# A change to a kernel

A Trainium2 kernel in raw Bass. Each change is traced through the code before it is run; then its result is given, and at the end why.

## The inputs

From the reference program:

~~~python
D_MODEL = 1024
BATCH = 1
SEQ = 256
DEPTH = 1
RET_HEADS = 4
RET_V_DIM = D_MODEL // 2 // RET_HEADS
RET_QK_DIM = RET_V_DIM // 2
RET_CHUNK = 128
ATT_HEAD_DIM = 64
ATT_HEADS = D_MODEL // 2 // ATT_HEAD_DIM
DILATED_CONFIGS = ((128, 1), (512, 4), (2048, 16))
N_EXPERTS = 16
EC_CAPACITY_FACTOR = 2
D_FF_EXPERT = 2048
RET_QK_W = RET_HEADS * RET_QK_DIM
RET_V_W = RET_HEADS * RET_V_DIM
ATT_W = ATT_HEADS * ATT_HEAD_DIM
MIX_WIDTH = RET_V_W + ATT_W
IN_PROJ_WIDTH = 2 * RET_QK_W + 2 * RET_V_W + 3 * ATT_W
RMS_EPS = 1e-6
GN_EPS = 1e-5
MASK_VALUE = -1e30
DEPTH_2 = 2
P_DIM = 256
D_FF = 2816
ML_HEADS = 4
ML_QK_DIM = 64
ML_V_DIM = 128
ML_CHUNK = 64
SW_Q_HEADS = 8
SW_KV_HEADS = 2
SW_HEAD_DIM = 64
WINDOW = 128
REL_BUCKETS = 32
REL_MAX_DIST = 128
EPS = 1e-6
ML_QK_W = ML_HEADS * ML_QK_DIM
ML_V_W = ML_HEADS * ML_V_DIM
SW_Q_W = SW_Q_HEADS * SW_HEAD_DIM
SW_KV_W = SW_KV_HEADS * SW_HEAD_DIM
_drawn_inputs = setup_inputs
def setup_inputs(seed=0):
    out = dict(first_inputs(seed))
    for name, value in second_inputs(seed + 1).items():
        if name != "x":
            out[name + "_2"] = value
    return out
def setup_inputs(seed=0):
    import zlib
    import numpy as np
    out = dict(_drawn_inputs(seed))
    spreads = {}
    factors = {'g_pre_mix': 3.146,
     'g_post_ffn': 8.0,
     'b_igate_2': 200.0,
     'ml_out_norm_2': 3.366,
     'q_norm_2': 8.0,
     'k_norm_2': 8.0,
     'sinks_2': 198.662,
     'ple_norm_2': 52.507,
     'rel_bias_2': 2.764,
     'ffn2_norm_2': 3.596}
    for name, (base, spread) in spreads.items():
        noise = np.random.default_rng([zlib.crc32(name.encode()), seed]).standard_normal(out[name].shape)
        drawn = base * np.exp(spread * noise) if base else spread * noise
        out[name] = __import__('jax').numpy.asarray(drawn.astype(out[name].dtype))
    for name, factor in factors.items():
        out[name] = (out[name] * factor).astype(out[name].dtype)
    return out
~~~

## The kernel

This version passes the check below. Parts that the changes do not touch are left out, as marked.

~~~python
import numpy as np
import concourse.bass as bass
from concourse import mybir
from contextlib import ExitStack
F32 = mybir.dt.float32
ROUNDED = mybir.dt.float32r
ALU = mybir.AluOpType
ACT = mybir.ActivationFunctionType
AX = mybir.AxisListType
P = 128
D = 1024
TOK = 256
NT = TOK // P
KT = D // P
# ... lines 15 to 17 left out
NE, CAP, FE = 16, 32, 2048
# ... lines 19 to 25 left out
HALF = D // 2
R = 6
SLOT = 2048
ADA_WIDTH = 4 * 512
ADA_SLOTS = 6 * D // ADA_WIDTH * KT
IN_PIECES = [("ak", 2048), ("aq", 1536), ("av", 2560), ("rqk", 0), ("rv", 512), ("rg", 1024)]
ADA_AFTER = {("rqk", 0): 2, ("rqk", 1): 2, ("rv", 0): 2, ("rv", 1): 10}
POS_IN, POS_ADA, _pos = {}, list(range(KT)), KT
for _name, _ in IN_PIECES:
    for _half in range(2):
        POS_IN[_name, _half] = _pos
        _pos += 1
        POS_ADA += range(_pos, _pos + ADA_AFTER.get((_name, _half), 0))
        _pos += ADA_AFTER.get((_name, _half), 0)
# ... lines 40 to 45 stand in the diff
GROUP_SLOTS = GROUP * EXPERT_SLOTS
MOE_SLOTS = NE * EXPERT_SLOTS
FFN_STEP = 256
FFN_STEPS = DFF // FFN_STEP
FFN_SUBS = 2 * FFN_STEPS
# ... lines 51 to 53 left out
UNIT = 1024
UNIT_BUFFERS = 4
# ... lines 56 to 58 left out
OFF_FFN1 = 0
# ... lines 60 to 62 left out
OFF_WO = OFF_WB + 2
OFF_FFN2 = OFF_WO + 4
OFF_PLE = OFF_FFN2 + FFN_SLOTS
LAYER_SLOTS = OFF_PLE + 4
LAYER_UNITS = 2 * LAYER_SLOTS
# ... lines 68 to 105 left out
def turned_turn(name, l=0):
    return l * 5 + ("ffn1", "mix", "mixed", "ffn2", "ple").index(name)
# ... lines 108 to 116 left out
class InOrder:
# ... lines 118 to 123 left out
    def wait_ge(self, signal, value):
        self.settle()
        self.program.wait_ge(signal, value)
    def run(self, instruction, *args, **kwargs):
        self.settle()
        self.open = True
        return instruction(*args, **kwargs)
# ... lines 131 to 135 left out
def build(nc, a, const, skew, mod_rows, out):
    ctx = ExitStack()
    with ctx:
        S = Signals(nc, ctx)
# ... lines 140 to 143 left out
        ring = sb("ring", [P, R, SLOT])
        shared_at = nc.sbuf_base
        moe_ring = sb("moe_ring", [P, 3, BIG_SLOT])
        units = nc.alloc_sbuf_tensor_at("units", [P, 2, UNIT_BUFFERS, UNIT], ROUNDED, offset=shared_at)
        hT_split = nc.alloc_sbuf_tensor_at("hT_split", [P, 2, KT, TOK], ROUNDED, offset=shared_at + 8 * UNIT_BUFFERS * UNIT)
# ... lines 149 to 156 left out
        hT = sb("hT", [P, KT, TOK])
# ... lines 158 to 176 left out
        PS = ctx.enter_context(nc.psum_tensor("PS", [P, 8, 512], F32))
# ... lines 178 to 198 left out
        def slot(pos, *dims):
            n = int(np.prod(dims))
# ... lines 201 to 217 stand in the diff
        moe_start = 5 * D
        g_post, g_pre_f, g_post_f = (wide[:, i, :] for i in (1, 2, 3))
# ... lines 220 to 222 left out
        g_pre, shift_m, scale_m = small[:, 56:64], small[:, 64:72], small[:, 72:80]
# ... lines 224 to 232 left out
        rg = first.take(NT, HALF)
# ... lines 234 to 269 left out
        ffn = Region(0)
# ... lines 271 to 302 left out
        def stage_units(off, slots, first=0, last=None):
            return range(2 * off + first, 2 * (off + slots) if last is None else 2 * off + last)
        def gate_up_weights(pos, c, part):
            return slot(pos + 3 * (c // 2) + part, KT, FFN_STEP)[:, :, (c % 2) * P:(c % 2 + 1) * P]
        def down_weights(pos, c):
            return slot(pos + 3 * (c // 2) + 2, 2, D)[:, c % 2, :]
        def unit(part, u, *dims):
# ... lines 310 to 315 stand in the diff
        block = ctx.enter_context(nc.Block())
        FILLS = LAYER_SLOTS // R
        @block.sync
        def _(sp):
            def fill(pos, src, before=0):
# ... lines 321 to 327 stand in the diff
                dst = slot(pos, *src.shape[1:])
                sp.dma_start(dst, src).then_inc(S[f"slot{pos % R}_full"], 16)
            w_ada = a["w_ada"][0].rearrange("(p k) n -> p k n", k=KT)
            w_in = a["w_in"][0].rearrange("(k p) n -> p k n", k=KT)
            w_out = a["w_out"][0].rearrange("(k p) n -> p k n", k=KT)
            def constant(name, dst, signal):
                at, n = CONST_AT[name]
                sp.dma_start(dst, const[0:dst.shape[0], at:at + n]).then_inc(S[signal], 16)
            def small_fills(name):
                if name == "ak":
# ... lines 338 to 340 left out
                    sp.wait_ge(S["relb_masked"], 1)
                    sp.dma_start(relb[0:BUCKETS, :], a["rel_bias_2"]).then_inc(S["relb_full"], 16)
                    constant("dist", dist, "const_full")
                    constant("ln_count", ln_count, "const_full")
                elif name == "aq":
# ... lines 346 to 348 left out
                    sp.dma_start(cst[:, P:NKEPT], const[:, P:NKEPT]).then_inc(S["const_full"], 16)
                elif name == "av":
                    for i, gain in enumerate(("g_post_mix", "g_pre_ffn", "g_post_ffn")):
                        sp.dma_start(wide[:, i + 1, :], a[gain][0].partition_broadcast(P)).then_inc(S["late_full"], 16)
# ... lines 353 to 357 left out
            for name, col in IN_PIECES:
                for half in range(2):
                    fill(POS_IN[name, half], w_in[:, 4 * half:4 * half + 4, col:col + 512])
                    for _ in range(ADA_AFTER.get((name, half), 0)):
                        ada_fill(i)
# ... lines 363 to 374 stand in the diff
                sp.wait_ge(S["big_used"], before + (i + 1))
                sp.dma_start(big(i, *src.shape[1:]), src).then_inc(S[f"big{i % BIG}_full"], 16)
            with sp.Fori(0, NQ) as q:
                for r in range(GROUP):
                    at = r * EXPERT_SLOTS
                    for part, w in enumerate(("w_gate_e", "w_up_e")):
# ... lines 381 to 386 left out
            with sp.Fori(0, LAYERS) as l:
                def layer_constants():
                    sp.wait_ge(S["skew_written"], 16)
                    sp.dma_start(band, bass.AP(skew.tensor, P, [[3 * P - 1, P], [3 * P * P, SW_H], [1, TOK]])).then_inc(
                        S["band_full"], 16)
                    sp.dma_start(p_("ffn1"), a["ffn1_norm_2"][1 - l].rearrange("(p k) -> p k", k=KT)).then_inc(
# ... lines 393 to 396 left out
                    for name, src in (("b_i", "b_igate_2"), ("b_f", "b_fgate_2")):
                        sp.dma_start(p_(name)[0:ML_H, :], a[src][l].rearrange("(h o) -> h o", o=1)).then_inc(
                            S["par_full"], 16)
                    sp.dma_start(p_("ml_gain"), a["ml_out_norm_2"][l].rearrange("h d -> (h d)").partition_broadcast(P)).then_inc(
# ... lines 401 to 405 left out
                def ffn(pos, wi, wo, beside=None):
                    wi_l = a[wi][l].rearrange("(p k) n -> p k n", k=KT)
                    def step(i, at, before):
                        for part in range(2):
                            fill(at + part, wi_l[:, :, bass.ds(i * FFN_STEP + part * DFF, FFN_STEP)], before)
                        fill(at + 2, a[wo][l, bass.ds(i * FFN_STEP, FFN_STEP), :].rearrange(
                            "(u p) n -> p u n", u=2), before)
                    with sp.Fori(0, FFN_PAIRS) as b:
                        for i in range(2):
                            step(b * 2 + i, pos + 3 * i, l * LAYER_SLOTS + b * R)
                    if beside is not None:
                        beside()
                    step(FFN_STEPS - 1, pos + 3 * (FFN_STEPS - 1), l * LAYER_SLOTS)
# ... lines 419 to 442 left out
        def _(pool):
# ... lines 444 to 490 left out
        def _(program):
# ... lines 492 to 502 left out
            for i, name in enumerate(("ret_decay_fwd", "ret_decay_bwd")):
                program.dma_start(lgt[:, 4 * i:4 * i + 4], row(a[name][0])).then_inc(S["decay_full"], 16)
            def square_sum(src, t, into, unread, scale=1.0 / 32):
                activation(unread, src, ACT.Square, scale=scale, accum_out=into[:, t:t + 1]).then_inc(
# ... lines 507 to 512 stand in the diff
            for t in range(NT):
                square_sum(x[:, t, :], t, ms, hn[:, t, :])
            act.wait_ge(S["row_roots"], norm_turn("pre0"))
            activation(hn[:, 0, :], x[:, 0, :], ACT.Copy, scale=ms[:, 0:1]).then_inc(S["xn"], 1)
# ... lines 517 to 530 stand in the diff
            activation(rep, PS[0:SW_H, 6, 0:3 * P], ACT.Copy).then_inc(S["rep_copied"], 1)
# ... lines 532 to 537 stand in the diff
                    last = activation(scores[:, h % 2, t * TOK:(t + 1) * TOK], scores[:, h % 2, t * TOK:(t + 1) * TOK],
                                        ACT.Exp, bias=att_stat[:, 0, h, t:t + 1],
                                        accum_out=att_stat[:, 1, h, t:t + 1])
                last.then_inc(S["att_p"], 1)
            def att_copy(h):
# ... lines 543 to 545 left out
                activation(scores[:, 2 + h % 2, :], PS[:, 6, :], ACT.Copy).then_inc(S["att_pT"], 1)
            def gate_tanh(t):
# ... lines 548 to 573 stand in the diff
                square_sum(x[:, t, :], t, ms, unread(t))
            for t in range(NT):
                act.wait_ge(S["first_T"], t + 5)
                activation(hT[:, 0:4, t * P:(t + 1) * P], PS[:, 4 + 2 * t, :].rearrange("p (k n) -> p k n", k=4),
                           ACT.Copy).then_inc(S["first_hT"], 1)
                activation(hn_split[:, 0, t, :], hn[:, t, :], ACT.Copy).then_inc(S["hn_hi"], 1)
# ... lines 580 to 585 left out
            for k in range(0, KT, 2):
                act.wait_ge(S["gathered"], k + 1)
                activation(xeT[:, k, :], PS[:, k, :], ACT.Copy).then_inc(S["xeT"], 1)
            act.wait_ge(S["gathered"], KT + 1)
            activation(GT.rearrange("p q n -> p (q n)"), two_banks(4), ACT.Copy).then_inc(S["GT"], 1)
            program.dma_start(p_("ffn1"), a["ffn1_norm_2"][0].rearrange("(p k) -> p k", k=KT)).then_inc(
                S["gain_full"], 16)
            for q in act.loop(NQ):
                for r in range(GROUP):
                    before = BIG + q * GROUP_SLOTS + r * EXPERT_SLOTS
                    act.wait_ge(S["big_used"], before + KT // 2)
                    activation(e_tanh, PS[:, 2, :], ACT.Tanh, scale=0.5).then_inc(S["e_tanh"], 1)
                    act.wait_ge(S["e_tr"], q * GROUP + r + 1)
                    activation(e_hT.rearrange("p s n -> p (s n)"), PS[:, 4, :], ACT.Copy).then_inc(S["e_hT"], 1)
# ... lines 600 to 632 left out
            def norm_T_hi(name, l):
                for k in range(KT):
                    if k < 4:
                        act.wait_ge(S["turned"], 4 * turned_turn(name, l) + (k + 1))
                    else:
                        act.wait_ge(S["hT"], KT * split_turn(name, l) + (k - 3))
                    activation(hT_split[:, 0, k, :], PS[:, turned_bank(name) + k % 4, (k // 4) * TOK:(k // 4) * TOK + TOK],
                               ACT.Copy, scale=1.0 if name == "mixed" else p_(name)[:, k:k + 1]).then_inc(S["hT_hi"], 1)
            def ffn_tanh(off, hidden, base, fills):
                def sub(c, hidden, base, fills):
# ... lines 643 to 646 left out
                    if c + 1 < FFN_SUBS:
                        down_hi(off, c + 1, base, fills)
                down_hi(off, 0, base, fills)
                for b in act.loop(FFN_PAIRS):
                    for c in range(4):
                        sub(c, hidden + b * 4, base + b * 12, fills + b * 16)
# ... lines 653 to 659 stand in the diff
                norm("ffn1", "x_layer", (NT * l + 1, NT * l + 2), l)
                gate_up_hi(OFF_FFN1, 1, before, layer_fills)
                ffn_tanh(OFF_FFN1, l * 2 * FFN_SUBS, before, layer_fills)
# ... lines 663 to 665 left out
                def piece_done(j):
                    act.wait_ge(S["unit_used"], before + 2 * (OFF_Z + 2 * j + 2))
# ... lines 668 to 670 left out
                activation(up_first, two_banks(4), ACT.Copy).then_inc(S["up_copied"], 1)
# ... lines 672 to 769 left out
        def _(program):
            V = nc.vector
            dve = InOrder(V, program)
            tt = lambda *args, **kwargs: dve.run(V.tensor_tensor, *args, **kwargs)
            ts = lambda *args, **kwargs: dve.run(V.tensor_scalar, *args, **kwargs)
# ... lines 775 to 782 left out
            ts(c_wide, wide_of(silu_c, 32), 0.5, None, ALU.mult).then_inc(S["c_wide"], 1)
            dve.wait_ge(S["row_roots"], norm_turn("pre1"))
            ts(hn[:, 1, :], x[:, 1, :], ms[:, 1:2], None, ALU.mult).then_inc(S["xn"], 1)
            dve.wait_ge(S["decay_full"], 32)
            ts(lg_m, lgt, 0.0, None, ALU.min)
            stt(lg_a, lg_m, -2.0, lgt, ALU.mult, ALU.add).then_inc(S["lg_abs"], 1)
            def ada_row(chunk, bias):
                dve.wait_ge(S["ada_done"], chunk + 1)
                tt(ada_rows[chunk], PS[:, 7, :], bias, ALU.add).then_inc(S["ada_row"], 1)
            dve.wait_ge(S["pre_full"], 80)
            ada_row(0, b_rows)
            dve.wait_ge(S["first_T"], 2)
            ada_col = PS[:, 6, :].rearrange("p (j g q) -> p g j q", j=4, g=4)
            by_k = lambda v: v.rearrange("p (g j) -> p g j", g=2)
            dve.run(V.tensor_copy, by_k(shift_m), ada_col[:, 0:2, :, 0])
# ... lines 798 to 807 stand in the diff
            for h in range(RET_H):
                backward = early[:, 0:NT * TOK]
# ... lines 810 to 819 stand in the diff
                stt(att_bias.rearrange("p a b -> p (a b)"), dist, -slope, ln_count, ALU.mult, ALU.add)
                dve.wait_ge(S["att_s"], h + 1)
                if h >= 2:
                    dve.wait_ge(S["att_t"], h - 1)
                s_h = scores[:, h % 2, :].rearrange("p (t n) -> p t n", t=NT)
                stt(s_h, PS[:, 4 + h % 2, :].rearrange("p (t n) -> p t n", t=NT), DH ** -0.5, att_bias,
                    ALU.mult, ALU.add)
                dve.run(V.tensor_reduce, att_stat[:, 0, h, :], s_h, AX.X, ALU.max, negate=True).then_inc(S["att_scores"], 1)
            def ret_weight(h):
# ... lines 829 to 837 stand in the diff
                    PS[:, 0:2, :].rearrange("p b n -> p (b n)")).then_inc(S["in_copied"], 1)
            ada_row(1, b_late[:, 0, :])
            att_scores(6)
            dve.wait_ge(S["decay"], RET_H)
            ret_weight(0)
            ret_weight(1)
            att_scores(7)
            ret_weight(2)
            ret_weight(3)
            ada_row(2, b_late[:, 1, :])
            dve.wait_ge(S["ret_y"], 1)
            ret_out = PS[:, 0:2, :].rearrange("p t (h d) -> p t h d", h=RET_H)
            by_head = lambda v: v.rearrange("p (t h) -> p t h", t=NT)
            dve.run(V.reduce_sum, by_head(head_mean[:, :]), ret_out, AX.X)
            ts(head_mean[:, :], head_mean[:, :], -1.0 / RET_DV, None, ALU.mult)
            yc = heads(hn[:, :, 0:HALF], RET_H)
            tt(yc, ret_out, wide_of(by_head(head_mean[:, :]), RET_DV), ALU.add).then_inc(S["gn_read"], 1)
            stt(heads(hn[:, :, HALF:D], RET_H), yc, 1.0 / RET_DV, yc, ALU.mult, ALU.mult)
            dve.run(V.reduce_sum, by_head(head_ms[:, :]), heads(hn[:, :, HALF:D], RET_H), AX.X).then_inc(S["var_ret"], 1)
            dve.wait_ge(S["head_roots"], 1)
            tt(yc, yc, wide_of(by_head(head_ms[:, :]), RET_DV), ALU.mult)
            def gated_y(t):
                dve.wait_ge(S["rg_tanh"], t + 1)
                stt(rg[:, t, :], rg_tanh[:, t, :], 1.0, PS[:, 4 + t, :], ALU.add, ALU.mult)
                stt(hn[:, t, 0:HALF], hn[:, t, 0:HALF], 0.5, rg[:, t, :], ALU.mult, ALU.mult).then_inc(S["y_rows"], 1)
            gated_y(0)
            dve.wait_ge(S["att_p"], ATT_H)
            dve.run(V.reciprocal, att_stat[:, 2, :, :], att_stat[:, 1, :, :])
# ... lines 866 to 880 stand in the diff
                dve.wait_ge(S["row_roots"], norm_turn(f"post{t}"))
                stt(x[:, t, :], hn[:, t, :], ms_post[:, t:t + 1], x[:, t, :], ALU.mult, ALU.add).then_inc(S["x_mid"], 1)
                tt(hn[:, t, :], x[:, t, :], mod[:, 4, :], ALU.mult)
                dve.wait_ge(S["row_roots"], norm_turn(f"moe{t}"))
                stt(hn[:, t, :], hn[:, t, :], ms[:, t:t + 1], mod[:, 3, :], ALU.mult, ALU.add).then_inc(S["h_moe"], 1)
# ... lines 886 to 892 left out
            for t in range(NT):
                dve.wait_ge(S["first_T"], t + 5)
                dve.run(V.tensor_copy, hT[:, 4:8, t * P:(t + 1) * P],
                        PS[:, 5 + 2 * t, :].rearrange("p (k n) -> p k n", k=4)).then_inc(S["first_hT"], 1)
# ... lines 897 to 905 left out
            tt(aff, aff, wide_of(rt_stat[:, 2, :], NE), ALU.mult).then_inc(S["selected"], 1)
# ... lines 907 to 963 left out
            def ffn_hidden(off, hidden, base):
                def sub(c, hidden, base):
# ... lines 966 to 968 left out
                    dve.wait_ge(S["unit_used"], base + (2 * off + gate_unit(c) + 2))
                    tt(act_, PS[:, c % 4, 0:TOK], root_row, ALU.mult).then_inc(S["f_gate"], 1)
# ... lines 971 to 976 left out
                    tt(hid_split[:, 1, c % 2, :], act_, hid_split[:, 0, c % 2, :].bitcast(F32),
                       ALU.subtract).then_inc(S["f_hid"], 1)
# ... lines 979 to 983 left out
                for c in range(4 * FFN_PAIRS, FFN_SUBS):
                    sub(c, hidden, base)
            def add_rows(name, scale, signal, l, off):
                bank = 0 if name == "mixed" else 4
                for t in range(NT):
# ... lines 989 to 1000 stand in the diff
                split_rest(2 * OFF_FFN1 + 1, gate_up_weights(POS_LAYER + OFF_FFN1, 0, 1), before)
                gate_up_rest(OFF_FFN1, 1, before)
                row_of_roots(3 * l + 1)
                ffn_hidden(OFF_FFN1, l * 2 * FFN_SUBS, before)
# ... lines 1005 to 1007 left out
                def used_to(off):
                    dve.wait_ge(S["unit_used"], before + 2 * off)
                piece_rest(0, 0, 2)
                dve.wait_ge(S["row_roots"], scaled_turn("ffn1", l))
# ... lines 1012 to 1190 left out
                for n in range(2):
                    dve.wait_ge(S["ple_up"], 2 * NT * l + 3 + n)
                    part = slice(512 * n, 512 * n + 512)
# ... lines 1194 to 1197 left out
        def _(pe):
            mm = nc.tensor.matmul
            def full(pos, fills=0):
                pe.wait_ge(S[f"slot{pos % R}_full"], fills + 16 * (pos // R + 1))
            def transpose_rows(name, src, need, l, bank=4, alone=tuple(range(KT))):
                def turn(ks, t):
# ... lines 1204 to 1219 left out
            hT_tile = lambda k, t: hT[:, k, t * P:(t + 1) * P]
            pe.wait_ge(S["c_wide"], 1)
            def ada_product(i):
# ... lines 1223 to 1228 left out
                last.then_inc(S["slot_used"], 1)
            def ada_products(first, n):
                for i in range(first, first + n):
# ... lines 1232 to 1234 left out
                    if i % KT == KT - 1:
                        pe.drain().then_inc(S["ada_done"], 1)
# ... lines 1237 to 1244 left out
            last.then_inc(S["first_T"], 1)
            ada_products(4, 4)
            pe.wait_ge(S["pre_full"], 80)
            nc.tensor.transpose(PS[:, 5, 0:KT], g_pre_rows, ident[0:KT, 0:KT])
            pe.wait_ge(S["ada_row"], 1)
# ... lines 1250 to 1275 stand in the diff
            for half in range(2):
                in_columns("ak", 4, half)
            piece_end()
            pe.wait_ge(S["relb_full"], 32)
            mm(PS[0:SW_H, 6, 0:3 * P], relb[:, :], bucket[0:BUCKETS + 1, :], start=True, stop=True).then_inc(S["rep"], 1)
            for half in range(2):
# ... lines 1282 to 1321 left out
            for h in range(ATT_H):
# ... lines 1323 to 1352 left out
                elif h == 6:
                    pe.wait_ge(S["ret_w"], RET_H)
                    for t in range(NT):
                        for g in range(RET_H):
                            for st in range(NT):
# ... lines 1358 to 1369 stand in the diff
            pe.wait_ge(S["att_pT"], ATT_H)
            pe.wait_ge(S["y_rows"], 2)
            for k in range(4, KT):
                for t in range(NT):
# ... lines 1374 to 1386 stand in the diff
            pe.wait_ge(S["y_rows"], 3)
            for k in range(4):
# ... lines 1389 to 1398 stand in the diff
                    last = nc.tensor.transpose(PS[:, 4 + 2 * t + k // 4, (k % 4) * P:(k % 4 + 1) * P], hn[:, t, k:D:KT], ident)
                last.then_inc(S["first_T"], 1)
# ... lines 1401 to 1407 stand in the diff
            last.then_inc(S["logits"], 1)
# ... lines 1409 to 1436 left out
            with pe.Fori(0, NQ) as q:
# ... lines 1438 to 1440 left out
                for r in range(GROUP):
# ... lines 1442 to 1465 left out
                    for j in range(4):
# ... lines 1467 to 1474 left out
                        last.then_inc(S["big_used"], 1)
                pe.wait_ge(S["GT_group"], q + 1)
                pe.wait_ge(S["y_copied"], (q + 1) * GROUP)
                for t in range(NT):
                    for n in range(2):
                        last = mm(PS[:, 6 * t + n, :], GT_group[:, t * P:(t + 1) * P], Y[:, 512 * n:512 * n + 512],
                                  start=False, stop=False, skip_group_check=True)
                    last.then_inc(S["combined" if t == 1 else "combined_first"], 1)
            with pe.Fori(0, LAYERS) as l:
                layer_fills = l * (LAYER_SLOTS // R * 16)
                def split_mm(out, lhs, rhs, start, stop, **flags):
                    passes = [mm(out, lhs[i], rhs[j], start=start and i + j == 0, stop=stop and i == 1, **flags)
# ... lines 1487 to 1493 stand in the diff
                        take(u)
                        for kk in range(per_unit):
                            k = first_k + n * per_unit + kk
                            if turn is not None:
                                pe.wait_ge(S["hT"], KT * turn + (k + 1))
                            w = [unit(i, u, per_unit, width)[:, kk, :] for i in range(2)]
                            for m, (out_, lhs, rhs) in enumerate(outs(w, k)):
                                flags = {} if by_bank == 1 else {"skip_group_check": True}
                                first, last = split_mm(out_, lhs, rhs, start=(k == 0 and m % by_bank == 0),
                                                       stop=(k == n_k - 1), **flags)
                                if u % 2 == 1 and kk + m == 0:
                                    first.then_inc(S["slot_used"], 1)
                        last.then_inc(S["unit_used"], 1)
# ... lines 1507 to 1513 left out
                def tile_rows(us, ks, t, n_k, bank, lhs, turn=None):
                    for k, u in zip(ks, us):
                        if t == 0:
                            take(u)
                            if turn is not None:
                                pe.wait_ge(S["hT"], KT * turn + (k + 1))
# ... lines 1520 to 1533 left out
                def ffn(off, hidden, base, turn, name):
                    def up(c, base, turn=None):
                        for part in range(2):
                            n = 2 * off + gate_unit(c) + part
                            pe.wait_ge(S["unit_split"], base + (n + 1))
                            for k in range(KT):
                                if turn is not None and part == 0:
                                    pe.wait_ge(S["hT"], KT * turn + (k + 1))
                                first, last = split_mm(PS[:, c % 4, part * TOK:(part + 1) * TOK],
                                                       [unit(i, n, KT, P)[:, k, :] for i in range(2)],
                                                       [hT_split[:, i, k, :] for i in range(2)],
                                                       start=(k == 0), stop=(k == KT - 1))
                                if k == 0 and c % 2 == 1:
                                    first.then_inc(S["slot_used"], 1)
                            last.then_inc(S["unit_used"], 1)
                    def down(c, hidden, base):
                        n = 2 * off + down_unit(c)
                        pe.wait_ge(S["f_hid"], hidden + (c + 1))
                        pe.wait_ge(S["unit_split"], base + (n + 1))
                        for t in range(NT):
                            for half in range(2):
                                first, last = split_mm(
                                    PS[:, 4 + 2 * t + half, :],
                                    [hid_split[:, i, c % 2, t * P:(t + 1) * P] for i in range(2)],
                                    [unit(i, n)[:, 512 * half:512 * half + 512] for i in range(2)],
                                    start=False, stop=False, skip_group_check=True)
                                if t + half == 0 and c % 2 == 1:
                                    first.then_inc(S["slot_used"], 1)
                            if t == 0 and c == FFN_SUBS - 1:
                                last.then_inc(S["rows_done"], 1)
                        last.then_inc(S["unit_used"], 1)
                    up(0, base, turn)
                    row_of_roots(name, l)
                    for b in range(4):
                        mm(PS[:, 4 + b, 0:2], zeros[0:1, 0:P], zeros[0:1, 0:2], start=True, stop=False,
                           skip_group_check=True)
                    with pe.Fori(0, FFN_PAIRS) as b:
                        for c in range(4):
                            up(c + 1, base + b * 12)
                            down(c, hidden + b * 4, base + b * 12)
                    for c in range(4 * FFN_PAIRS, FFN_SUBS):
                        if c + 1 < FFN_SUBS:
# ... lines 1576 to 1582 stand in the diff
                        for j in range(2):
                            last = mm(PS[:, bank + n, :], pT[:, j, t * P:(t + 1) * P],
# ... lines 1585 to 1740 left out
                tile_rows(wb, range(4), 0, 4, 6, hT_rows).then_inc(S["rows_done"], 1)
                tile_rows(wb, range(4), 1, 4, 0, hT_rows)
# ... lines 1743 to 1749 stand in the diff
_INS = [
    "x", "c", "w_ada", "b_ada", "g_pre_mix", "g_post_mix", "g_pre_ffn", "g_post_ffn", "w_in", "ret_decay_fwd",
    "ret_decay_bwd", "w_out", "w_router", "w_gate_e", "w_up_e", "w_down_e", "p_2", "ffn1_norm_2", "ffn1_wi_2",
# ... lines 1753 to 1780 left out
def kernel(**inputs):
# ... lines 1782 to 1785 left out
    for name in _INS:
        v = np.ascontiguousarray(inputs[name].swapaxes(2, 3) if name == "p_2" else inputs[name])
        arrays[f"in_{name}"] = v
        args[name] = nc.dram_tensor(f"in_{name}", v.shape, mybir.dt.from_np(v.dtype), kind="ExternalInput").ap()
# ... lines 1790 to 1797 left out
~~~

## The check

Each version is built for the chip and then run in the instruction-level simulator with its race detector on. The run must end, and the outputs must be finite and agree with the reference within bounds. A version can fail by a data race, a semaphore race, a deadlock, NaN or inf, wrong values, a read of memory that it has not written, or a refusal by the build. The simulator fills memory that was never written with NaN and refuses most reads of bytes that still belong to an earlier tile.

## Change 1, to the kernel above

~~~diff
--- before.py
+++ after.py
@@ -40,6 +40,11 @@
 assert len(POS_ADA) == ADA_SLOTS
 POS_WOUT = _pos
 POS_LAYER = POS_WOUT + 4
+FIRST_UNIT = {name: 4 * i for i, (name, _) in enumerate(IN_PIECES)}
+FIRST_UNIT["out"] = 4 * len(IN_PIECES)
+FIRST_UNITS = FIRST_UNIT["out"] + KT
+FIRST_SLOT = [POS_IN[name, half] for name, _ in IN_PIECES for half in range(2)] + list(range(POS_WOUT, POS_LAYER))
+OUT_ORDER = list(range(4, KT)) + list(range(4))
 BIG = 8
 BIG_SLOT = 2 * SLOT
 EXPERT_SLOTS = 12
@@ -201,17 +206,17 @@
             v = ring[:, pos % R, 0:n]
             return v.rearrange("p (a b) -> p a b", a=dims[0]) if len(dims) == 2 else v
         def ring_pair(m):
-            return (POS_LAYER + 2 * (m - 3)) % R
+            return (POS_LAYER + 2 * (m - 1)) % R
         def big(i, *dims):
             m = i % BIG
-            if m < 3:
-                v = moe_ring[:, m, :]
-            elif m == 6:
+            if m == 0:
                 v = wide.rearrange("p a n -> p (a n)")
-            elif m == 7:
+            elif m < 4:
+                v = ring[:, ring_pair(m):ring_pair(m) + 2, :].rearrange("p a n -> p (a n)")
+            elif m < 7:
+                v = moe_ring[:, m - 4, :]
+            else:
                 v = turned_and_rows
-            else:
-                v = ring[:, ring_pair(m):ring_pair(m) + 2, :].rearrange("p a n -> p (a n)")
             return v.rearrange("p (a b) -> p a b", a=dims[0])
         first = Region(0)
         mod = first.take(6, D)
@@ -310,6 +315,8 @@
             n = int(np.prod(dims)) if dims else UNIT
             v = units[:, part, u % UNIT_BUFFERS, 0:n]
             return v.rearrange("p (k n) -> p k n", k=dims[0]) if len(dims) == 2 else v
+        def first_part(n):
+            return slot(FIRST_SLOT[n // 2], SLOT)[:, (n % 2) * UNIT:(n % 2 + 1) * UNIT]
         def half_slot(u, width):
             n = 2 * width if width < D else D
             return slot(POS_LAYER + u // 2, 2 * n)[:, (u % 2) * n:(u % 2 + 1) * n], n
@@ -321,7 +328,7 @@
                 if pos >= R:
                     sp.wait_ge(S["slot_used"], before + (pos - R + 1))
                 if POS_LAYER <= pos < POS_LAYER + R:
-                    sp.wait_ge(S["big_used"], BIG + MOE_SLOTS - 4 + (pos - POS_LAYER) // 2)
+                    sp.wait_ge(S["big_used"], BIG + MOE_SLOTS - 6 + (pos - POS_LAYER) // 2)
                 n = 1
                 for s in src.shape[1:]:
                     n *= s
@@ -363,12 +370,14 @@
                         i += 1
                 small_fills(name)
             for i in range(4):
-                fill(POS_WOUT + i, w_out[:, 2 * i:2 * i + 2, :])
+                fill(POS_WOUT + i, w_out[:, OUT_ORDER[2 * i]:OUT_ORDER[2 * i] + 2, :])
             def big_fill(i, src, before):
-                if 3 <= i < 6:
-                    sp.wait_ge(S["slot_used"], POS_LAYER - R + 2 * (i - 3) + 2)
-                elif i == 6:
+                if i == 0:
                     sp.wait_ge(S["x_mid"], 1)
+                elif i < 4:
+                    sp.wait_ge(S["slot_used"], POS_LAYER - R + 2 * (i - 1) + 2)
+                elif i == 4:
+                    sp.wait_ge(S["mixed"], NT)
                 elif i == 7:
                     sp.wait_ge(S["logits"], 1)
                     sp.wait_ge(S["hn_split"], 1)
@@ -507,6 +516,14 @@
                     S["mean_squares"], 1)
             def two_banks(b):
                 return PS[:, b:b + 2, :].rearrange("p b n -> p (b n)")
+            def first_hi(*ns):
+                for n in ns:
+                    pos = FIRST_SLOT[n // 2]
+                    if n % 2 == 0:
+                        act.wait_ge(S[f"slot{pos % R}_full"], 16 * (pos // R + 1))
+                    if n >= UNIT_BUFFERS:
+                        act.wait_ge(S["unit_used"], n - UNIT_BUFFERS + 1)
+                    activation(unit(0, n), first_part(n), ACT.Copy).then_inc(S["unit_hi"], 1)
             act.wait_ge(S["c_full"], 16)
             activation(c_tanh, c_col, ACT.Tanh, scale=0.5).then_inc(S["c_tanh"], 1)
             act.wait_ge(S["x_full"], 16)
@@ -517,14 +534,21 @@
             act.wait_ge(S["lg_abs"], 1)
             activation(lg_a, lg_a, ACT.Exp, scale=-1.0)
             activation(lg_a, lg_a, ACT.Ln, bias=1.0).then_inc(S["lg_ln"], 1)
+            first_hi(0)
             act.wait_ge(S["mod_cols"], 1)
-            for k in (0, 1, 4, 5):
+            for k in range(KT):
                 last = activation(hT[:, k, :], PS[:, k // 2, (k % 2) * TOK:(k % 2) * TOK + TOK], ACT.Identity,
                                   scale=scale_m[:, k:k + 1], bias=shift_m[:, k:k + 1])
-            last.then_inc(S["h_pre"], 1)
+                if k % 2 == 0:
+                    last = activation(hT_split[:, 0, k, :], hT[:, k, :], ACT.Copy)
+                last.then_inc(S["h_rows"], 1)
+                if k % 2 == 1 and k < 6:
+                    first_hi(k // 2 + 1)
+            first_hi(4, 5)
             for h in range(RET_H):
                 act.wait_ge(S["decay_arg"], h + 1)
                 activation(decay[:, h, :], decay[:, h, :], ACT.Exp).then_inc(S["decay"], 1)
+            first_hi(6, 7)
             act.wait_ge(S["piece_done"], 1)
             activation(akT.rearrange("p a n -> p (a n)"), two_banks(4), ACT.Copy).then_inc(S["cols_copied"], 1)
             act.wait_ge(S["rep"], 1)
@@ -532,6 +556,7 @@
             act.wait_ge(S["rep_copied"], 1)
             program.dma_start(skew.rearrange("h p n -> h p n"), rep.unsqueeze(1).to_broadcast([SW_H, P, 3 * P])).then_inc(
                 S["skew_written"], 16)
+            first_hi(*range(8, 15))
             def att_exp(h):
                 act.wait_ge(S["att_scores"], h + 1)
                 for t in range(NT):
@@ -548,26 +573,37 @@
                 act.wait_ge(S["rg_done"], t + 1)
                 activation(rg_tanh[:, t, :], PS[:, 4 + t, :], ACT.Tanh, scale=0.5).then_inc(S["rg_tanh"], 1)
             att_exp(0)
+            first_hi(15)
             att_exp(1)
             for h in range(ATT_H):
                 att_copy(h)
                 if h + 2 < ATT_H:
                     att_exp(h + 2)
+                if h < 4:
+                    first_hi(16 + 2 * h, 17 + 2 * h)
                 if h == 1:
                     act.wait_ge(S["piece_done"], 4)
                     activation(qkT.rearrange("p a n -> p (a n)"), two_banks(0), ACT.Copy).then_inc(S["cols_copied"], 1)
                 if h == 6:
                     gate_tanh(0)
+            def y_hi(bank, k):
+                activation(hT_split[:, 0, k:k + 2, :].rearrange("p k n -> p (k n)"), PS[:, bank, :], ACT.Copy).then_inc(
+                    S["h_rows"], 1)
+            first_hi(24, 25, 26)
             act.wait_ge(S["first_T"], 3)
-            activation(hT[:, 4:6, :].rearrange("p k n -> p (k n)"), PS[:, 6, :], ACT.Copy).then_inc(S["first_hT"], 1)
+            y_hi(6, 4)
+            y_hi(7, 6)
+            first_hi(27)
             gate_tanh(1)
+            first_hi(28, 29, 30, 31)
             act.wait_ge(S["first_T"], 4)
-            activation(hT[:, 0:2, :].rearrange("p k n -> p (k n)"), PS[:, 4, :], ACT.Copy).then_inc(S["first_hT"], 1)
+            y_hi(4, 0)
+            y_hi(5, 2)
             unread = lambda t: scores[:, 2 * t:2 * t + 2, :].rearrange("p a n -> p (a n)")
             for t in range(NT):
                 act.wait_ge(S["mixed"], t + 1)
                 square_sum(two_banks(2 * t), t, ms_post, unread(t))
-                act.wait_ge(S["x_mid"], t + 1)
+                act.wait_ge(S["x_mid"], t + 2)
                 if t == 0:
                     program.dma_start(w_router, a["w_router"][0].rearrange("(p k) e -> p k e", k=KT)).then_inc(
                         S["router_full"], 16)
@@ -653,7 +689,7 @@
                 for c in range(4 * FFN_PAIRS, FFN_SUBS):
                     sub(c, hidden, base, fills)
             for l in act.loop(LAYERS):
-                before = l * LAYER_UNITS
+                before = FIRST_UNITS + l * LAYER_UNITS
                 layer_fills = l * (LAYER_SLOTS // R * 16)
                 gate_up_hi(OFF_FFN1, 0, before, layer_fills)
                 act.wait_ge(S["gain_full"], (l + 1) * 16)
@@ -798,10 +834,19 @@
             dve.run(V.tensor_copy, g_pre, PS[:, 5, 0:KT])
             stt(by_k(scale_m), ada_col[:, 2:4, :, 0], 1.0, by_k(g_pre), ALU.add, ALU.mult).then_inc(S["mod_cols"], 1)
             dve.wait_ge(S["first_T"], 1)
-            for k in (2, 3, 6, 7):
-                last = ts(hT[:, k, :], PS[:, k // 2, (k % 2) * TOK:(k % 2) * TOK + TOK], scale_m[:, k:k + 1],
-                          shift_m[:, k:k + 1], ALU.mult, ALU.add)
-            last.then_inc(S["h_pre"], 1)
+            def first_lo(*ns):
+                for n in ns:
+                    dve.wait_ge(S["unit_hi"], n + 1)
+                    tt(unit(1, n), first_part(n), unit(0, n).bitcast(F32), ALU.subtract).then_inc(S["unit_split"], 1)
+            for k in range(KT):
+                dve.wait_ge(S["h_rows"], k + 1)
+                if k % 2 == 1:
+                    dve.run(V.tensor_copy, hT_split[:, 0, k, :], hT[:, k, :])
+                tt(hT_split[:, 1, k, :], hT[:, k, :], hT_split[:, 0, k, :].bitcast(F32), ALU.subtract).then_inc(
+                    S["first_hT"], 1)
+                if k % 2 == 0:
+                    first_lo(k // 2)
+            first_lo(4, 5)
             dve.wait_ge(S["lg_ln"], 1)
             tt(lg, lg_m, lg_a, ALU.subtract)
             dve.wait_ge(S["rel_full"], 32)
@@ -810,10 +855,13 @@
                 ts(backward, rel[:, 1, :], lg[:, 4 + h:5 + h], None, ALU.mult)
                 stt(decay[:, h, :], rel[:, 0, :], lg[:, h:h + 1], backward,
                     ALU.mult, ALU.add).then_inc(S["decay_arg"], 1)
+            first_lo(6, 7, 8, 9)
             for done, b, dst in ((2, 0, aqT), (3, 2, av)):
                 dve.wait_ge(S["piece_done"], done)
                 dve.run(V.tensor_copy, dst.rearrange("p a n -> p (a n)"),
                         PS[:, b:b + 2, :].rearrange("p b n -> p (b n)")).then_inc(S["in_copied"], 1)
+                if done == 2:
+                    first_lo(*range(10, 15))
             dve.wait_ge(S["const_full"], 48)
             def att_scores(h):
                 slope = 2.0 ** (-8.0 * (h + 1) / ATT_H)
@@ -829,9 +877,12 @@
                 dve.wait_ge(S["ret_s"], h + 1)
                 stt(decay[:, h, :], PS[:, h % 2, :], RET_DK ** -0.5, decay[:, h, :], ALU.mult,
                     ALU.mult).then_inc(S["ret_w"], 1)
-            for h in range(5):
+            att_scores(0)
+            first_lo(15)
+            att_scores(1)
+            for h in range(2, 6):
                 att_scores(h)
-            att_scores(5)
+                first_lo(12 + 2 * h, 13 + 2 * h)
             dve.wait_ge(S["late_full"], 112)
             dve.wait_ge(S["piece_done"], 5)
             dve.run(V.tensor_copy, rv.rearrange("p a n -> p (a n)"),
@@ -866,15 +917,23 @@
             dve.wait_ge(S["att_av"], ATT_H)
             tt(heads(hn[:, :, HALF:D], ATT_H), heads(PS[:, 2:4, :], ATT_H),
                wide_of(att_stat[:, 2, :, :].rearrange("p h t -> p t h"), DH), ALU.mult).then_inc(S["y_rows"], 1)
+            def y_lo(turn, bank, k):
+                dve.wait_ge(S["h_rows"], KT + turn)
+                tt(hT_split[:, 1, k:k + 2, :].rearrange("p k n -> p (k n)"), PS[:, bank, :],
+                   hT_split[:, 0, k:k + 2, :].rearrange("p k n -> p (k n)").bitcast(F32), ALU.subtract).then_inc(
+                    S["first_hT"], 1)
+            first_lo(24, 25, 26)
+            y_lo(1, 6, 4)
+            y_lo(2, 7, 6)
+            first_lo(27)
             gated_y(1)
-            dve.wait_ge(S["first_T"], 3)
-            dve.run(V.tensor_copy, hT[:, 6:8, :].rearrange("p k n -> p (k n)"), PS[:, 7, :]).then_inc(S["first_hT"], 1)
-            dve.wait_ge(S["first_T"], 4)
-            dve.run(V.tensor_copy, hT[:, 2:4, :].rearrange("p k n -> p (k n)"), PS[:, 5, :]).then_inc(S["first_hT"], 1)
+            first_lo(28, 29, 30, 31)
+            y_lo(3, 4, 0)
+            y_lo(4, 5, 2)
             dve.wait_ge(S["mod_full"], 32)
             tt(mod[:, 2, :], mod[:, 2, :], g_post, ALU.mult)
             stt(mod[:, 4, :], mod[:, 4, :], 1.0, g_pre_f, ALU.add, ALU.mult)
-            tt(mod[:, 5, :], mod[:, 5, :], g_post_f, ALU.mult)
+            tt(mod[:, 5, :], mod[:, 5, :], g_post_f, ALU.mult).then_inc(S["x_mid"], 1)
             for t in range(NT):
                 dve.wait_ge(S["mean_squares"], norm_turn(f"post{t}"))
                 tt(hn[:, t, :], PS[:, 2 * t:2 * t + 2, :].rearrange("p b n -> p (b n)"), mod[:, 2, :], ALU.mult)
@@ -989,12 +1048,12 @@
                     if t == 0:
                         dve.wait_ge(S["rows_done"], rows_turn(name, l))
                     else:
-                        dve.wait_ge(S["unit_used"], l * LAYER_UNITS + 2 * off)
+                        dve.wait_ge(S["unit_used"], FIRST_UNITS + l * LAYER_UNITS + 2 * off)
                     stt(x[:, t, :], PS[:, bank + 2 * t:bank + 2 * t + 2, :].rearrange("p b n -> p (b n)"), scale(t),
                         x[:, t, :], ALU.mult, ALU.add).then_inc(S[signal], 1)
             by_root = lambda t: ms_scaled[:, t:t + 1]
             for l in dve.loop(LAYERS):
-                before = l * LAYER_UNITS
+                before = FIRST_UNITS + l * LAYER_UNITS
                 split_rest(2 * OFF_FFN1, gate_up_weights(POS_LAYER + OFF_FFN1, 0, 0), before)
                 dve.wait_ge(S["gain_full"], (l + 1) * 16)
                 norm_T_rest("ffn1", l)
@@ -1250,26 +1309,42 @@
             for j in range(4):
                 last = nc.tensor.transpose(PS[:, 6, j * P:(j + 1) * P], ada_rows[0][:, j * P:(j + 1) * P], ident)
             last.then_inc(S["first_T"], 1)
-            pe.wait_ge(S["h_pre"], 2)
-            def in_half(name, half):
-                full(POS_IN[name, half])
-                return [(k, slot(POS_IN[name, half], 4, 512)[:, k % 4, :]) for k in range(4 * half, 4 * half + 4)]
+            def split_mm(out, lhs, rhs, start, stop, **flags):
+                passes = [mm(out, lhs[i], rhs[j], start=start and i + j == 0, stop=stop and i == 1, **flags)
+                          for i, j in ((0, 0), (0, 1), (1, 0))]
+                return passes[0], passes[-1]
+            h_rows = lambda k, t: [hT_split[:, i, k, t * P:(t + 1) * P] for i in range(2)]
+            def take_first(n):
+                pe.wait_ge(S["unit_split"], n + 1)
+            def in_units(name, half):
+                for n in (FIRST_UNIT[name] + 2 * half, FIRST_UNIT[name] + 2 * half + 1):
+                    for kk in range(2):
+                        yield n, kk, 2 * (n - FIRST_UNIT[name]) + kk, [unit(i, n, 2, 512)[:, kk, :] for i in range(2)]
             def in_columns(name, bank, half):
-                for k, w in in_half(name, half):
+                for n, kk, k, w in in_units(name, half):
+                    if kk == 0:
+                        take_first(n)
+                    if name == "ak":
+                        pe.wait_ge(S["first_hT"], k + 1)
                     for part in range(4):
-                        last = mm(PS[:, bank + part // 2, (part % 2) * TOK:(part % 2) * TOK + TOK],
-                                  w[:, part * P:(part + 1) * P], hT[:, k, :], start=(k == 0 and part % 2 == 0),
-                                  stop=(k == KT - 1 and part % 2 == 1), skip_group_check=True)
-                last.then_inc(S["slot_used"], 1)
-            def in_rows(name, bank, half):
-                for k, w in in_half(name, half):
-                    for t in range(NT):
-                        last = mm(PS[:, bank + t, :], hT_tile(k, t), w, start=(k == 0), stop=(k == KT - 1))
-                last.then_inc(S["slot_used"], 1)
-            def gate_rows_of(t, halves_):
-                for half in halves_:
-                    for k, w in in_half("rg", half):
-                        last = mm(PS[:, 4 + t, :], hT_tile(k, t), w, start=(k == 0), stop=(k == KT - 1))
+                        first_, last = split_mm(
+                            PS[:, bank + part // 2, (part % 2) * TOK:(part % 2) * TOK + TOK],
+                            [v[:, part * P:(part + 1) * P] for v in w], [hT_split[:, i, k, :] for i in range(2)],
+                            start=(k == 0 and part % 2 == 0), stop=(k == KT - 1 and part % 2 == 1), skip_group_check=True)
+                        if n % 2 == 1 and kk + part == 0:
+                            first_.then_inc(S["slot_used"], 1)
+                    if kk == 1:
+                        last.then_inc(S["unit_used"], 1)
+            def in_rows(name, bank, half, tiles=range(NT)):
+                for n, kk, k, w in in_units(name, half):
+                    if kk == 0 and 0 in tiles:
+                        take_first(n)
+                    for t in tiles:
+                        first_, last = split_mm(PS[:, bank + t, :], h_rows(k, t), w, start=(k == 0), stop=(k == KT - 1))
+                        if n % 2 == 1 and kk + t == 0:
+                            first_.then_inc(S["slot_used"], 1)
+                    if kk == 1 and 1 in tiles:
+                        last.then_inc(S["unit_used"], 1)
                 return last
             def piece_end():
                 pe.drain().then_inc(S["piece_done"], 1)
@@ -1358,12 +1433,13 @@
                                 last = mm(PS[:, t, g * P:(g + 1) * P], decay[:, g, st * TOK + t * P:st * TOK + (t + 1) * P],
                                           rv[:, st, g * P:(g + 1) * P], start=(st == 0), stop=(st == NT - 1))
                     last.then_inc(S["ret_y"], 1)
-                    gate_rows_of(0, (0, 1)).then_inc(S["rg_done"], 1)
+                    in_rows("rg", 4, 0, (0,))
+                    in_rows("rg", 4, 1, (0,)).then_inc(S["rg_done"], 1)
                 else:
-                    gate_rows_of(1, (0,))
+                    in_rows("rg", 4, 0, (1,))
             att_av(ATT_H - 1)
-            gate_rows_of(1, (1,)).then_inc(S["rg_done"], 1)
-            pe.drain().then_inc(S["slot_used"], 2)
+            in_rows("rg", 4, 1, (1,))
+            pe.drain().then_inc(S["rg_done"], 1)
             def y_turn(k, t, bank):
                 return nc.tensor.transpose(PS[:, bank + (k % 4) // 2, (k % 2) * TOK + t * P:(k % 2) * TOK + (t + 1) * P],
                                            hn[:, t, k * P:(k + 1) * P], ident)
@@ -1374,13 +1450,20 @@
                     last = y_turn(k, t, 6)
             last.then_inc(S["first_T"], 1)
             pe.wait_ge(S["gn_read"], 1)
-            pe.wait_ge(S["first_hT"], 2)
+            pe.wait_ge(S["first_hT"], KT + 2)
             def out_rows(t, ks):
                 for k in ks:
-                    full(POS_WOUT + k // 2)
-                    for n in range(2):
-                        last = mm(PS[:, 2 * t + n, :], hT_tile(k, t), slot(POS_WOUT + k // 2, 2, D)[:, k % 2, 512 * n:512 * n + 512],
-                                  start=(k == 4), stop=(k == 3))
+                    n = FIRST_UNIT["out"] + OUT_ORDER.index(k)
+                    if t == 0:
+                        take_first(n)
+                    for half in range(2):
+                        first_, last = split_mm(PS[:, 2 * t + half, :], h_rows(k, t),
+                                                [unit(i, n)[:, 512 * half:512 * half + 512] for i in range(2)],
+                                                start=(k == 4), stop=(k == 3))
+                        if t + half == 0 and n % 2 == 1:
+                            first_.then_inc(S["slot_used"], 1)
+                    if t == 1:
+                        last.then_inc(S["unit_used"], 1)
                 return last
             for t in range(NT):
                 out_rows(t, range(4, KT))
@@ -1389,10 +1472,10 @@
                 for t in range(NT):
                     last = y_turn(k, t, 4)
             last.then_inc(S["first_T"], 1)
-            pe.wait_ge(S["first_hT"], 4)
+            pe.wait_ge(S["first_hT"], KT + 4)
             out_rows(0, range(4)).then_inc(S["mixed"], 1)
-            out_rows(1, range(4)).then_inc(S["mixed"], 1)
-            pe.drain().then_inc(S["slot_used"], 4)
+            out_rows(1, range(4))
+            pe.drain().then_inc(S["mixed"], 1)
             for t in range(NT):
                 pe.wait_ge(S["h_moe"], t + 1)
                 for k in range(KT):
@@ -1401,7 +1484,7 @@
                 if t == 0:
                     pe.wait_ge(S["router_full"], 16)
                     pe.wait_ge(S["const_full"], 48)
-                pe.wait_ge(S["first_hT"], 4 + 2 * (t + 1))
+                pe.wait_ge(S["first_hT"], KT + 4 + 2 * (t + 1))
                 for k in range(KT):
                     last = mm(PS[:, 0, t * NE:(t + 1) * NE], hT_tile(k, t), w_router[:, k, :], start=(k == 0),
                               stop=(k == KT - 1))
@@ -1487,7 +1570,7 @@
                               for i, j in ((0, 0), (0, 1), (1, 0))]
                     return passes[0], passes[-1]
                 def take(u):
-                    pe.wait_ge(S["unit_split"], l * LAYER_UNITS + (u + 1))
+                    pe.wait_ge(S["unit_split"], FIRST_UNITS + l * LAYER_UNITS + (u + 1))
                 def halves_product(us, first_k, n_k, width, outs, turn=None, by_bank=1):
                     per_unit = half_slot(0, width)[1] // width
                     for n, u in enumerate(us):
@@ -1576,7 +1659,7 @@
                             up(c + 1, base)
                         down(c, hidden, base)
                 transpose_rows("ffn1", x, "x_layer", l, alone=(0, 4, 1, 5))
-                ffn(OFF_FFN1, l * 2 * FFN_SUBS, l * LAYER_UNITS, turned_turn("ffn1", l), "ffn1")
+                ffn(OFF_FFN1, l * 2 * FFN_SUBS, FIRST_UNITS + l * LAYER_UNITS, turned_turn("ffn1", l), "ffn1")
                 transpose_rows("mix", x, "x_ffn1", l, 0)
                 def ple_up(t, bank):
                     for n in range(2):
@@ -1743,7 +1826,7 @@
                 transpose_rows("mixed", hn, "hn", l)
                 rows_by_tile(OFF_WO, turned_turn("mixed", l), 0)
                 transpose_rows("ffn2", x, "x_mix", l)
-                ffn(OFF_FFN2, l * 2 * FFN_SUBS + FFN_SUBS, l * LAYER_UNITS, turned_turn("ffn2", l), "ffn2")
+                ffn(OFF_FFN2, l * 2 * FFN_SUBS + FFN_SUBS, FIRST_UNITS + l * LAYER_UNITS, turned_turn("ffn2", l), "ffn2")
                 transpose_rows("ple", x, "x_ffn2", l, 0)
                 rows_by_tile(OFF_PLE, turned_turn("ple", l), 4)
                 ple_up(1, 2)
~~~

### Trace

1. The hunks, in order.
   - Constants: FIRST_UNIT (0,4,8,12,16,20,"out"=24), FIRST_UNITS=32, FIRST_SLOT, OUT_ORDER.
   - `ring_pair`/`big`: slot 0 is `wide`, 1–3 ring pairs, 4–6 `moe_ring`, 7 unchanged.
   - `first_part` is new. The layer-fill bound on big_used goes from -4 to -6, the w_out order changes, and big_fill has new waits (x_mid, slot_used, mixed).
   - ACT: `first_hi` writes `units` part 0 and incs unit_hi. It now makes all eight hT rows, with even hi rows into hT_split. y_hi replaces the hT copies, x_mid waits move to t+2, and the layer base gains 32.
   - DVE: `first_lo` (unit_split), row splits (first_hT), y_lo, and an extra x_mid increment.
   - PE: split_mm triples, take_first, slot_used/unit_used increments, removed slot drains, drains for rg_done/mixed, first_hT thresholds of KT+n.

2. Memory. `units` is 2*4*1024*4 = 32768 B at shared_at; hT_split is 2*8*256*4 = 16384 B behind it. Together they make 49152 B, the size of moe_ring (3*4096*4). So the new early use overlays big slots 4–6. No allocation grows.

3. Can an expert fill overwrite live units? Fill 4 waits `S["mixed"], NT`, and the second mixed comes from `pe.drain()` after the last out_rows. ACT and DVE writes to units were awaited by PE through unit_split and first_hT. Fills 5 and 6 are issued later on the same queue. Closed.

4. Fill 0 into `wide` waits x_mid 1, on `tt(mod[:, 5, :], ..., g_post_f, ...)`, after the g_post and g_pre_f reads on the same chained engine. ACT's t+2 then names the same residual write that t+1 named. Fills 1–3 wait slot_used POS_LAYER-4, -2 and 0, matching the two ring slots of each pair.

5. Layer fills. Index c is consumed when big_used reaches 8+c+1. Ring pairs m=1,2,3 are last used at 185,186,187, needing 194,195,196; BIG+192-6+{0,1,2} gives those. Closed.

6. Does the layer's unit write still follow the expert reads of moe_ring? Before, POS_LAYER's fill waited for index 187, past moe_ring's last use at 186. Now it waits for 185, while moe_ring is last read at 188–190, the last expert's down weights. `gate_up_hi(OFF_FFN1, 0, before, layer_fills)` is the first printed ACT line of a layer. A `unit_used` bound (about 29 of 32) would not protect. The protection can come from ACT work after the expert loop: the post-expert norm needs squares of the rows that PE publishes with combined/combined_first, and PE waits `y_copied` before those matmuls, so every down product is finished. ACT lines 600–632 are left out, so that wait is not visible. Every `square_sum` printed is an ACT activation, so the norm wait is expected there, but this stays the least covered place.

7. Slot and unit mapping. A slot has 2048 elements, a unit 1024. For ak, n=0 holds k=0,1 and n=3 holds k=6,7; `k = 2*(n-FIRST)+kk` agrees. For w_out, slot 0 holds rows 4,5, and OUT_ORDER.index(4)=0 gives n=24; k=3 gives n=31, the last half of the last slot. Closed.

8. First trip. ACT `first_hi(0)` waits position 8, slot 2, full≥32; that fill waits slot_used 3, which ada products supply without this ACT step. mod_cols follows first_T 2, so banks 0–3 are written. Row k=0: ACT writes hT, then hi, then h_rows=1; DVE writes lo, first_hT=1. Row 1: DVE copies hi itself, then lo. PE waits first_hT k+1 and unit_split n+1. The same-engine read-back goes through the `activation` and `dve.run` chaining. Closed.

9. Unit reuse. `first_hi(4,5)` needs unit_used 1 and 2, from PE's ak units 0 and 1, whose lows DVE does at k=0 and k=2. hi(8) needs unit_used 5, n=4, split by first_lo(4,5). `first_lo(6,7,8,9)` needs hi(9), placed after rep; rep needs only ak, relb and constants. hi(14) needs n=10, available after lo(10). No cycle.

10. Middle trip, the attention loop. lo(15) follows scores 0, and lo(16,17) follows scores 2. ACT issues hi(16,17) after exp 2, (18,19) after exp 3, (20,21) after exp 4, (22,23) after exp 5. hi(22) needs unit_used 19, so rv half 1 must be consumed without att_copy(4). PE lines 1323–1352 are left out. `ADA_AFTER` (2,2,2,10) and ACT's piece_done 4 wait at h==1 indicate one half per head, with rv half 1 at h=3. No printed cycle.

11. rg. Tile 0 reads units 20–23 and increments slot_used twice; tile 1 reads them again and increments unit_used. They stay resident because hi(24) needs unit_used 21. Removing the drain loses no count: one increment per odd unit, so 2 for rg and 4 for w_out. The early slot release is safe, since unit_split means the raw slot was read by both ACT and DVE.

12. Last trip. lo(24–26) and y_lo(1,2) run after gated_y(0), which satisfies y_rows 2. h_rows goes 9..12, and y_lo waits 9..12. While DVE reads bank 6, ACT reads bank 7; the Trainium skill's PSUM page forbids two engines on one bank and quadrant at once, and these banks differ. y_lo(2) waits until ACT has left bank 7. First_hT reaches 10, and PE takes units 24–27; lo(27) precedes gated_y(1). Then unit_used 25–28 frees 28–31. y_rows 3 frees bank 5 before y_turn, first_hT reaches 12, and the router waits 14 and 16. Hi rows 0–3 are rewritten only after first_T 4, past every projection read.

13. Accumulation. In in_columns, start is set only on pass (0,0) of k=0 at an even part. The odd part finds clear bits, overwrites, then adds, as the PSUM page describes; bank order is preserved. Operands on both sides are float32r, and GPSIMD touches no PSUM here. `last` never receives two increments: tile 0 of rg and of out carries only the row signal, while tile 1 uses drains.

14. Layer counts. 32 is a multiple of four, so buffer indices stay aligned. The printed ACT, DVE and PE bases all gain FIRST_UNITS.

15. Forecast: no printed line fails. The riskiest access is layer 0's first unit write over moe_ring (step 6); `pe.wait_ge(S["y_copied"], ...)` ahead of the combined signals closes it if ACT's post-expert norm awaits them, as its data need requires. A pass is expected, with a possible race there as the alternative.

Verdict before the run: it passes the check (chance of passing: 73 in 100).

### Result

The version deadlocked.

~~~text
DeadlockException: Deadlock detected!
simulate(): machine quiescent with 41 timeline(s) still parked — deadlock:
  core 0 I-1247: parked on SemWait { wait: SyncWait { sync_type: semaphore, id: 104, ant_name: Some("slot4_full"), wait_mode: sem_ge_imm, wait_value: Some(96), wait_reg: None }, receive_overhead_ns: 4 }
  core 0 I-133: parked on SemWait { wait: SyncWait { sync_type: semaphore, id: 106, ant_name: Some("slot_used"), wait_mode: sem_ge_imm, wait_value: Some(27), wait_reg: None }, receive_overhead_ns: 0 }
  core 0 I-2800: parked on SemWait { wait: SyncWait { sync_type: semaphore, id: 156, ant_name: Some("unit_hi"), wait_mode: sem_ge_imm, wait_value: Some(21), wait_reg: None }, receive_overhead_ns: 7 }
  core 0 I-5034: parked on SemWait { wait: SyncWait { sync_type: semaphore, id: 169, ant_name: Some("att_pT"), wait_mode: sem_ge_imm, wait_value: Some(4), wait_reg: None }, receive_overhead_ns: 29 }
[cut]
~~~

## Trying a fix

The printed message, which is cut, shows ACT on `slot4_full` 96. That is position 34, the first half of rg, which `first_hi(20, 21)` awaits at h==2 of the attention loop. SP waits `slot_used` 27, so it is still filling position 32. Counting `ADA_AFTER`, positions 24 to 33 are ada fills, and the 26 releases end chunk 1. PE waits `att_pT` 4, which ACT gives only at h==3. DVE waits `unit_hi` 21 in `first_lo(20, 21)` after `att_scores(4)`, before `ada_row(1)`, which chunk 2 likely awaits because it reuses bank 7. Position 34 needs 29 releases, so these waits form a cycle. The added rg splits in both loops set it off. Units 20 to 23 must be split after chunk 2 can run and before PE's rg product at h==6. ACT can do this after `att_exp(7)`, and DVE after `ada_row(2)`. Moving only one side leaves a cycle.

~~~diff
--- before.py
+++ after.py
@@ -580,6 +580,8 @@
                 if h + 2 < ATT_H:
                     att_exp(h + 2)
-                if h < 4:
+                if h < 2:
                     first_hi(16 + 2 * h, 17 + 2 * h)
+                if h == 5:
+                    first_hi(20, 21, 22, 23)
                 if h == 1:
                     act.wait_ge(S["piece_done"], 4)
@@ -883,5 +885,6 @@
             for h in range(2, 6):
                 att_scores(h)
-                first_lo(12 + 2 * h, 13 + 2 * h)
+                if h < 4:
+                    first_lo(12 + 2 * h, 13 + 2 * h)
             dve.wait_ge(S["late_full"], 112)
             dve.wait_ge(S["piece_done"], 5)
@@ -897,4 +900,5 @@
             ret_weight(3)
             ada_row(2, b_late[:, 1, :])
+            first_lo(20, 21, 22, 23)
             dve.wait_ge(S["ret_y"], 1)
             ret_out = PS[:, 0:2, :].rearrange("p t (h d) -> p t h d", h=RET_H)
~~~

ACT now supplies copies 0 to 5 and all exponentials before it waits for rg, and DVE reaches both ada rows. PE can then release positions 26 to 33 and take units 20 to 23 at h==6. The unit order and all counts stay the same. The left-out PE head order could still hold a cycle, and the first unit write over `moe_ring` in layer 0 has not been reached yet. A pass is likelier than not. Chance of passing: 77 in 100.

The patched version passed the check.

The run confirms the new order of waits and the 32 unit counts; the patched version was not run on a chip. The patch cures the fault. It gives up early splitting of units 20 to 23 beside heads 2 to 5. That moving ACT's side alone leaves a cycle follows from the printed order: `att_exp(5)` waits for `att_scores(5)`, which stands behind DVE's `first_lo(20, 21)`. For DVE's side alone it rests on the message's wait for `att_pT` 4, since PE's lines there are left out. No run tested a hunk alone. The try guessed, and marked as likely, that PE holds chunk 2 for `ada_row(1)`. No further place shows the slip.

## Why change 1 failed

A ring fill at position p needs `pos - R + 1` releases in order, so a wait for its full count is also a wait for the products of all positions up to p - R. An engine that waits in program order must not put such a wait ahead of work which those products need. In the earlier passing kernel PE alone waited for rg's slots, from head 6 on, behind its own ada products, so ACT and DVE never stood still for the ring there.

A chip would hang too: these waits are in the program, and the Trainium skill's page Debugging Trainium Hangs lists an unsatisfiable set of semaphore waits among the usual causes of a hang (not run).

The trace in hindsight. Step 10 failed: "hi(22) needs unit_used 19 ... No printed cycle." It tested the unit buffers and did not apply the other wait of `first_hi`, `slot{pos % R}_full`, to units 20 to 23. Step 8 had done that arithmetic for position 8 alone.

The count of 29 could be had from printed lines. So could the place of `ada_row(1, ...)`, which reads bank 7 behind the loop that holds `first_lo(20, 21)`. What PE does in heads 3 to 5 is left out, so that part of the cycle was open to suspicion and not to proof before the message.

Step 6's suspicion about `moe_ring` concerns code that the patched version shares; that version passed with the race detector on, though the ordering lines are not printed. Step 12 has a slip that changes nothing: `gated_y(0)` gives y_rows 1 and the attention write to `hn` gives 2, and both precede `first_lo(24, 25, 26)`. Step 15's forecast falls with step 10.

To carry over. When conversion of ring slots moves onto engines that also feed the consumer, compute each new wait's fill position and the slot_used it needs, then check that every consumption up to that count can happen without later work of the waiting engine.
